# A change to a kernel

A Trainium2 kernel in raw Bass. Each change is traced through the code before it is run; then its result is given, and at the end why.

## The inputs

From the reference program:

~~~python
D_MODEL = 1024
BATCH = 1
SEQ = 512
DEPTH = 2
N_MIXERS = 2
N_META = 16
N_HEADS = 8
HEAD_DIM = D_MODEL // (2 * N_HEADS)
V_DIM = 2 * HEAD_DIM
CONV_WIDTH = 3
CONV_GROUPS = 8
D_FF = 4 * D_MODEL
Q_BLOCK = 128
RMS_EPS = 1e-6
N_ATTN_LAYERS = (DEPTH + 1) // 2
N_CONV_LAYERS = DEPTH // 2
DEPTH_2 = 1
CHUNK = 64
D_MIX = D_MODEL
D_POOL = D_MIX // 2
POOL_WINDOWS = (2, 4, 8, 16)
N_POOL_GROUPS = len(POOL_WINDOWS)
POOL_GROUP = D_POOL // N_POOL_GROUPS
D_RWKV = D_MIX - D_POOL
RWKV_HEAD = 64
N_RWKV_HEADS = D_RWKV // RWKV_HEAD
DECAY_LORA = 64
AAA_LORA = 64
D_SHIFT = 3 * D_RWKV + DECAY_LORA + AAA_LORA
D_IN = 2 * D_POOL + D_SHIFT + D_RWKV
NORM_EPS = 1e-6
GN_EPS = 64e-5
_drawn_inputs = setup_inputs
def setup_inputs(seed=0):
    out = dict(first_inputs(seed))
    for name, value in second_inputs(seed + 1).items():
        if name != "x":
            out[name + "_2"] = value
    return out
def setup_inputs(seed=0):
    import zlib
    import numpy as np
    out = dict(_drawn_inputs(seed))
    spreads = {}
    factors = {'pool_scale_2': 7.931,
     'a0_2': 6.386,
     'k_k_2': 21.71,
     'k_a_2': 3.415,
     'gn_gain_2': 6.109,
     'gn_bias_2': 28.195}
    for name, (base, spread) in spreads.items():
        noise = np.random.default_rng([zlib.crc32(name.encode()), seed]).standard_normal(out[name].shape)
        drawn = base * np.exp(spread * noise) if base else spread * noise
        out[name] = __import__('jax').numpy.asarray(drawn.astype(out[name].dtype))
    for name, factor in factors.items():
        out[name] = (out[name] * factor).astype(out[name].dtype)
    return out
~~~

## The kernel

This version passes the check below. Parts that the changes do not touch are left out, as marked.

~~~python
from contextlib import ExitStack
import math
import numpy as np
import concourse.bass as bass
from concourse import mybir
F32 = mybir.dt.float32
F32R = mybir.dt.float32r
ACT = mybir.ActivationFunctionType
ALU = mybir.AluOpType
P = 128
D = 1024
KT = D // P
META, SEQ = 16, 512
TOK = META + SEQ
HEADS = 8
CW = 3
# ... lines 17 to 21 left out
NEED = (META - (CW - 1), TOK)
# ... lines 23 to 29 left out
V_A0, V_KK, V_KA, V_RK, V_GG, V_GB, V_FG = (V_W0 + 4 * i for i in range(1, 8))
V_END = V_FG + 8
C_IDENT, C_ONES, C_DIST = 0, P, 2 * P
C_BLK = C_DIST + TOK
# ... lines 34 to 36 left out
C_END = C_PFIX + 4 * 16
HD = 64
CH = 64
SUB = 16
NCH = SEQ // CH
PAIRS = 4
# ... lines 43 to 56 left out
def part(cols, half=None):
    return where(cols)[0] if half is None else [where(cols)[0][half]]
# ... lines 59 to 92 left out
def program(nc, xT, vecs, consts, mats, weights, out):
    NBLK = weights.shape[0]
    with ExitStack() as whole:
        def sb(name, shape, dt=F32, ctx=whole):
            return ctx.enter_context(nc.sbuf_tensor(name, shape, dt))
# ... lines 98 to 101 left out
        con = sb("con", [P, C_END])
        raw = sb("raw", [P, 2, D])
        whi = sb("whi", [P, 4, D], F32R)
        wlo = sb("wlo", [P, 4, D], F32R)
# ... lines 106 to 111 stand in the diff
        warm = sb("warm", [P, 1])
        mat = sb("mat", [P, 2 * SEQ])
# ... lines 114 to 116 left out
        NW = NEED[1] - NEED[0]
        ah = [sb("ah0", [P, KT, NW], F32R, first)]
        al = [sb("al0", [P, KT, NW], F32R, first)]
# ... lines 120 to 164 left out
        BK = sb("BK", [P, PAIRS, NCH, 2, CH], F32, second)
        bonus = sb("bonus", [P, PAIRS, SEQ], F32, second)
        g_end = sb("g_end", [P, PAIRS, NCH], F32, second)
        Sg = sb("Sg", [P, CH], F32, second)
        ET, B8 = (b.rearrange("p (c t) -> p c t", t=CH) for b in (k2[:], z[:, 0, 1:]))
        second.close()
# ... lines 171 to 177 stand in the diff
        PO = whole.enter_context(nc.psum_tensor("PO", [P, BANK], F32))
        PV = whole.enter_context(nc.psum_tensor("PV", [P, BANK], F32))
# ... lines 180 to 185 left out
        block_done = sem("block_done"); tile_out = sem("tile_out")
        x_hi = sem("x_hi"); x_ready = sem("x_ready")
        a_hi = sem("a_hi"); a_ready = sem("a_ready")
# ... lines 189 to 198 left out
        scores_ready = sem("scores_ready"); negs_ready = sem("negs_ready"); prob_ready = sem("prob_ready")
# ... lines 200 to 208 left out
        def S(name):
            if name not in sems:
                sems[name] = sem(name)
            return sems[name]
        def bank(n):
            return (G[0][:, 0:BANK], G[0][:, BANK:], G[1][:, 0:BANK], G[1][:, BANK:], ST[:, 0:BANK], ST[:, BANK:],
                    PO[:], PV[:])[n]
# ... lines 216 to 219 left out
        def col(v, p):
            return vec[:, v + p:v + p + 1]
        HALF = [slice(0, 4), slice(4, 8)]
        ROW = [slice(0, HD), slice(HD, P)]
        B_IN2, B_O2 = 192, 217
        ident = con[:, C_IDENT:C_IDENT + P]
# ... lines 226 to 261 left out
        TURNS = 3 * HEADS + 3
        def tiles(s):
            h, r = divmod(s - 2, 3)
            if not 0 <= h < HEADS:
                return []
            return [5 * h + i for i in ((0, 1), (2, 3), (4,))[r]]
# ... lines 268 to 271 left out
        def turned_head(s):
            h = HEADS - 1 if s == TURNS - 1 else (s - 7) // 3
            return h if (s % 3 == 1 and 0 <= h < HEADS - 1) or s == TURNS - 1 else None
        Z_SLOT = [0] + [i + p for p in range(PAIRS) for i in (1, 5, 9)]
        def feature_step(j):
            p, i = divmod(j - 2, 5)
            return (p, i) if j >= 2 and p < PAIRS else (None, None)
        START = [("gram", 0), ("gram", 1), ("lm", 0), ("lm", 1)]
        CHAIN = [("u", 0)] + [(n, c + d) for c in range(NCH - 1) for n, d in (("s", 0), ("u", 1))]
        NORM = ("y", "mu", "sq", "var", "sd", "rs", "sp", "gn", "bo", "ga")
        TAIL = CHAIN + [(n, 0) for n in NORM]
        HIGH, LOW = {1: 4, 2: 5, 4: 6}, {3: 4, 4: 5, 6: 6}
# ... lines 284 to 290 stand in the diff
            starts = {n + str(g): (n, g) for n, g in START}
            steps = [(system_, 0, *t) for t in START]
            for p in range(PAIRS):
# ... lines 294 to 328 left out
        def _(sp):
            def load_rows(k):
                sp.dma_start(hres[:, k], xT[k * P:(k + 1) * P, :]).then_inc(h_loaded[k], 16)
            def load_first(b):
                sp.dma_start(raw[:, b], weights[b]).then_inc(w_loaded[b], 16)
            sp.dma_start(vec[:, 0:V_SUBLN], vecs[:, 0:V_SUBLN]).then_inc(vec_loaded, 16)
            load_rows(0)
            load_first(0)
            sp.dma_start(con[:, 0:C_DIST], consts[:, 0:C_DIST]).then_inc(con_loaded, 16)
# ... lines 338 to 340 left out
            sp.dma_start(vec[:, V_SUBLN:], vecs[:, V_SUBLN:]).then_inc(vec2_loaded, 16)
            sp.dma_start(con[:, C_DIST:C_BLK], consts[:, C_DIST:C_BLK]).then_inc(dist_loaded, 16)
# ... lines 343 to 406 left out
        def _(act):
            def split(b, s):
                if isinstance(b, int):
                    if b >= NBLK:
                        return
                    act.wait_ge(w_loaded[s % 2], 16 * (b // 2 + 1))
                    if b >= 4:
                        act.wait_ge(block_done, b - 3)
                nc.scalar.activation(whi[:, s], raw[:, s % 2], ACT.Copy).then_inc(hi_ready, 1)
# ... lines 416 to 427 left out
            def stat_root(s, cols, half=None):
# ... lines 429 to 435 left out
                nc.scalar.activation(rms[:, tokens(cols, half)], ST[:, pieces[0][2]:pieces[-1][3]], ACT.Sqrt,
                                     scale=1.0 / D if s % 2 else 1.0 / (32 * D), bias=eps_t[:, 0:1])\
# ... lines 438 to 543 left out
            def turned_weights(t):
# ... lines 545 to 552 left out
                nc.scalar.activation(aT[0:META, t % 2, 0, 0:rows], mb[0:META, m0:m0 + rows], ACT.Copy).then_inc(at_copied, 1)
# ... lines 554 to 566 left out
            def exponentials(n):
                rows, w = queries(n % 5)[1], span(n % 5)
                for c in range(2):
                    act.wait_ge(negs_ready, 2 * n + c + 1)
                    if n >= 2:
                        act.wait_ge(at_ready, n - 1)
                    nc.scalar.activation(prob[0:rows, n % 2, c, 0:w], negs[0:rows, n % 2, c, 0:w], ACT.Exp, scale=-1.0,
                                         bias=nmax[0:rows, c, n:n + 1], accum_out=den[0:rows, c, n:n + 1])\
                        .then_inc(prob_ready, 1)
            def head_high(h):
                act.wait_ge(ot_ready, h + 1)
                nc.scalar.activation(ah[0][:, h, :], ST[:, where(NEED)[1]], ACT.Copy, scale=gsub[:, 0:1]).then_inc(a_hi, 1)
# ... lines 579 to 583 left out
            for s in range(TURNS):
                prev, cur = tiles(s - 1), tiles(s)
                if cur and s % 3 == 0:
# ... lines 587 to 589 left out
                        act.wait_ge(o_ready, 5 * (h - 1))
                    nc.scalar.activation(vtok[:, h % 2, 1:5, :], G[1][:, BANK:].rearrange("p (j v) -> p j v", v=P), ACT.Copy)\
                        .then_inc(v_copied, 1)
# ... lines 593 to 599 stand in the diff
                        exponentials(n)
                    for t in prev:
                        turned_weights(t)
                    for n in cur[1:]:
                        exponentials(n)
                else:
                    for k, t in enumerate(prev):
                        turned_weights(t)
                        if k < len(cur):
# ... lines 609 to 614 stand in the diff
                    for t in prev:
                        attended(t)
                elif s % 3 == 1 and prev:
                    attended(prev[1])
                if s % 3 == 1 and s < 24:
                    h = s // 3
                    if h >= 2:
                        act.wait_ge(negs_ready, 10 * (h - 1))
# ... lines 623 to 630 left out
            for j in range(KT):
# ... lines 632 to 635 left out
                nc.scalar.activation(ah[1][:, j, 0:SEQ], m[:, j, 2:2 + SEQ], ACT.Copy).then_inc(a_hi, 1)
            post_squares(B_CO, 2, OUT, 1, 2)
            mlp(1, OUT, 3, (2, 0))
            for j in range(25):
                split(B_IN2 + j + HELD, (B_IN2 + j) % 4)
                p, i = feature_step(j)
                if j == 1:
                    act.wait_ge(S("shifted"), 1)
                    nc.scalar.activation(tw[:], z[0:HD, 0, 1:], ACT.Tanh).then_inc(S("tanh_ready"), 1)
                if i == 0:
                    act.wait_ge(S("ww_ready"), p + 1)
                    if p >= 2:
                        act.wait_ge(S("BK_ready"), 4 * (p - 1))
                    nc.scalar.activation(sgs[p % 2], bank(4), ACT.Sigmoid, bias=col(V_W0, p)).then_inc(S("sg_ready"), 1)
                    act.wait_ge(S("aa_ready"), p + 1)
                    nc.scalar.activation(avs[p % 2], bank(5), ACT.Sigmoid, bias=col(V_A0, p)).then_inc(S("av_ready"), 1)
# ... lines 652 to 654 left out
                    nc.scalar.activation(kn[:], z[:, 1 + p, 1:], ACT.Square, scale=col(V_KK, p)).then_inc(S("ksq_ready"), 1)
                if i == 1:
                    act.wait_ge(S("knorm_sum"), p + 1)
                    nc.scalar.activation(kn[:], bank(6), ACT.Sqrt).then_inc(S("kn_ready"), 1)
                    act.wait_ge(S("cp_ready"), p + 1)
                    nc.scalar.activation(Gt[:], cs[:], ACT.Exp, scale=-DECAY).then_inc(S("Gt_ready"), 1)
                    nc.scalar.activation(Gi[:], cs[:], ACT.Exp, scale=DECAY).then_inc(S("Gi_ready"), 1)
                    nc.scalar.activation(Gp[:], Gp[:], ACT.Exp, scale=-DECAY).then_inc(S("Gp_ready"), 1)
# ... lines 663 to 665 left out
            def copy_out(need, n, done, dst, src):
                act.wait_ge(S(need), n)
                nc.scalar.activation(dst, src, ACT.Copy).then_inc(S(done), 1)
            def system(p, name, g):
# ... lines 670 to 685 left out
                elif name == "td":
                    copy_out("td_ready", n2, "td_out", PB2[:, g, 0], chunks(bank(4 + g)[:, 0:4 * CH]))
                    if g == 1:
                        copy_out("w_ready", p + 1, "w_out", Wm, chunks(bank(0)))
                elif name == "ht":
                    copy_out("ht_ready", n2, "ht_out", B8[:, HALF[g]], chunks(bank(4 + g)[:, 0:4 * CH]))
                elif name == "q":
                    copy_out("q_ready", p + 1, "q_out", BK[:, p, :, 0, :], chunks(bank(4)))
# ... lines 694 to 709 stand in the diff
                if k < 4:
                    act.wait_ge(S("ya_ready"), k + 1)
                else:
                    act.wait_ge(S("yb_ready"), k - 3)
                src = zu[:, k, PAD:] if k < 4 else z[:, 1 + k, 1:]
                nc.scalar.activation(x2h[:, k, :], src, ACT.Copy).then_inc(x_hi, 1)
# ... lines 716 to 729 left out
            for j in range(KT):
# ... lines 731 to 733 left out
                nc.scalar.activation(sq[:, j % 2, 0:SEQ], hres[:, j, META:], ACT.Square).then_inc(psq_ready, 1)
# ... lines 735 to 738 left out
            nc.scalar.activation(rms[:, 0:4], G[0][:, 0:4], ACT.Sqrt, scale=1.0 / D, bias=eps_t[:, 0:1]).then_inc(rms_ready, 1)
            act.wait_ge(S("rstd_spread"), 2)
            nc.scalar.activation(t1[:, 0, 0:SEQ], G[1][:, 0:BANK], ACT.Copy).then_inc(S("rstd_copied"), 1)
        @block.vector
        def _(dve):
            def stat_recip(s, cols, half=None):
                c = tokens(cols, half)
                dve.wait_ge(rms_ready, stat_count(s, half))
                nc.vector.reciprocal(rstd[:, s % 2, c], rms[:, c]).then_inc(rstd_ready, 1)
            def low_x(f, layer, n, k, cols, half=None):
# ... lines 749 to 752 left out
                nc.vector.scalar_tensor_tensor(lo[:, k, o], hres[:, k, c], gain(layer, n, k), hi[:, k, o].bitcast(F32),
                                               ALU.mult, ALU.subtract).then_inc(x_ready, 1)
            def add_square(i, j, cols, half=None):
                c = tokens(cols, half, cols[0])
                dve.wait_ge(psq_ready, POST_SQ * i + half_square(j, half))
                if j == 0:
                    nc.vector.tensor_copy(acc[:, c], sq[:, 0, c]).then_inc(psq_added, 1)
# ... lines 760 to 903 left out
            for a in range(2):
                nc.vector.tensor_tensor_reduce(lamt[:, a, :], lam[:, a, 0, :], lam[:, a, 1, :], 1.0, 0.0, ALU.mult,
                                               ALU.add, lamd[:, a:a + 1]).then_inc(lam_prod, 1)
# ... lines 907 to 923 left out
            def differences(t):
# ... lines 925 to 932 left out
                nc.vector.scalar_tensor_tensor(prob[0:rows, t % 2, 1, 0:w], prob[0:rows, t % 2, 1, 0:w],
                                               coef[0:rows, t:t + 1], prob[0:rows, t % 2, 0, 0:w],
                                               ALU.mult, ALU.add).then_inc(a_done, 1)
            def head_low(h):
                dve.wait_ge(a_hi, h + 1)
                nc.vector.scalar_tensor_tensor(al[0][:, h, :], ST[:, where(NEED)[1]], gsub[:, 0:1],
                                               ah[0][:, h, :].bitcast(F32), ALU.mult, ALU.subtract).then_inc(a_ready, 1)
            for s in range(TURNS):
                cur = tiles(s)
                if s == 2:
                    dve.wait_ge(lam_exp, 1)
# ... lines 944 to 950 stand in the diff
                    q0, rows = queries(i)
                    w = span(i)
                    sh = META + P * 3 - q0
                    dve.wait_ge(bias_ready, h + 1)
                    for c in range(2):
# ... lines 956 to 958 left out
                        nc.vector.tensor_tensor_reduce(negs[0:rows, n % 2, c, 0:w], (G[1], ST)[c][0:rows, score_start(i):score_start(i) + w],
                                                       biasT[0:rows, h % 2, sh:sh + w], -1.0, 3e38, ALU.add, ALU.min,
                                                       nmax[0:rows, c, n:n + 1]).then_inc(negs_ready, 1)
# ... lines 962 to 965 left out
                if s < 24:
                    h, r = divmod(s, 3)
                    dve.wait_ge(block_done, s + 1)
                    nc.vector.scalar_tensor_tensor((qT, kT, vT)[r][:, h % 2, :], qkv_acc(s)[:, pos], 0.125 if r == 0 else 1.0,
# ... lines 970 to 975 stand in the diff
            mlp(0, NEED, 2)
            last_tiles(1, B_MLP[0] + DOWN[3], NEED, B_MLP[0] + DOWN[2], (0, 3), (1, 0))
            def conv_tiles(j):
                return [cb[:, r] for r in range(3)] if j % 2 == 0 else [t1[:, 0, 0:NW], t1[:, 1, 0:NW], sq[:, 0, 0:NW]]
            def conv_tile(n):
                j, r = divmod(n, 3)
                b = B_CI + n
                dve.wait_ge(block_done, b + 1)
# ... lines 984 to 992 left out
            for j in range(KT):
# ... lines 994 to 1001 left out
                nc.vector.tensor_scalar(y, gated[:, 0:SEQ], taps[0], None, ALU.mult).then_inc(conv_step, 1)
# ... lines 1003 to 1007 left out
                nc.vector.tensor_tensor(y, y, own[:, 2:2 + SEQ], ALU.mult).then_inc(conv_step, 1)
                dve.wait_ge(conv_step, 5 * j + 5)
                dve.wait_ge(a_hi, 40 + j + 1)
                nc.vector.tensor_tensor(al[1][:, j, 0:SEQ], y, ah[1][:, j, 0:SEQ].bitcast(F32), ALU.subtract)\
                    .then_inc(a_ready, 1)
# ... lines 1013 to 1020 left out
            def input_tile(j):
                b = B_IN2 + j
                dst = z[:, Z_SLOT[j], 1:] if j < 13 else zu[:, j - 13, PAD:] if j < 17 else gate[:, j - 17]
                dve.wait_ge(block_done, b + 1)
# ... lines 1025 to 1028 left out
            for j in range(25):
# ... lines 1030 to 1032 left out
                if 1 <= j <= 13:
# ... lines 1034 to 1041 left out
                    nc.vector.scalar_tensor_tensor(zi[:, 1:], t1[:, i % 2, PAD:], col(V_MU, Z_SLOT[i]), zi[:, 1:], ALU.mult,
                                                   ALU.add).then_inc(S("shifted"), 1)
# ... lines 1044 to 1051 left out
                if i == 1:
# ... lines 1053 to 1056 left out
                    nc.vector.tensor_tensor(Gp[:], cs[:], sgs[p % 2], ALU.subtract).then_inc(S("cp_ready"), 1)
# ... lines 1058 to 1063 left out
                    nc.vector.scalar_tensor_tensor(k2[:], sgs[p % 2], 1.0, zk, ALU.add, ALU.mult).then_inc(S("k2_ready"), 1)
# ... lines 1065 to 1069 left out
                elif i == 3:
# ... lines 1071 to 1076 left out
                    nc.vector.scalar_tensor_tensor(cs[:], zk, col(V_KK, p), kn[:], ALU.mult, ALU.mult)\
                        .then_inc(S("kk_ready"), 1)
                    nc.vector.tensor_tensor(zr, zr, Gt[:], ALU.mult).then_inc(S("R_ready"), 1)
                    dve.wait_ge(S("kk_ready"), p + 1)
                    nc.vector.scalar_tensor_tensor(zk, cs[:], -1.0, Gp[:], ALU.mult, ALU.mult).then_inc(S("al_ready"), 1)
# ... lines 1082 to 1087 stand in the diff
                    for x in range(2):
                        r = ROW[x]
                        nc.vector.tensor_tensor(BK[r, p, :, x, :], chunks(avs[p % 2][r]), chunks(Gi[r]), ALU.mult)\
                            .then_inc(S("BK_ready"), 1)
                        nc.vector.tensor_tensor(BK[r, p, :, 1 - x, :], chunks(k2[r]), chunks(Gi[r]), ALU.mult)\
                            .then_inc(S("BK_ready"), 1)
            def mask(c0):
                return con[:, c0:c0 + CH].unsqueeze(1).to_broadcast([P, 4, CH])
            def system(p, name, k):
# ... lines 1097 to 1117 left out
                elif name == "turn":
                    dve.wait_ge(S("gram_out"), 12 * (p + 1))
                    for x in range(2):
                        r = ROW[x]
                        eye = con[r, C_IDENT + HD * x:C_IDENT + HD * x + HD].unsqueeze(1).to_broadcast([HD, NCH, CH])
                        nc.vector.tensor_tensor(Ya[r], DL[x][r], eye, ALU.add).then_inc(S("y1_out"), 1)
# ... lines 1124 to 1136 left out
            def tail(p, name, c):
                U = UV[p % 2]
                if name == "u":
                    if c == 0:
                        dve.wait_ge(S("q_out"), p + 1)
                        for x in range(2):
                            nc.vector.tensor_copy(U[x][ROW[x], 0, :], BK[ROW[x], p, 0, 0, :]).then_inc(S("u_out"), 1)
# ... lines 1144 to 1148 left out
                elif name == "s":
# ... lines 1150 to 1153 left out
                            .then_inc(S("s_out"), 1)
                    else:
                        dve.wait_ge(S("sg_out"), (NCH - 2) * p + c)
# ... lines 1157 to 1166 stand in the diff
                elif name == "gn":
                    dve.wait_ge(S("gn_spread"), p + 1)
                    nc.vector.scalar_tensor_tensor(gn_c, gn_c, col(V_GG, p), bank(7), ALU.mult, ALU.mult)\
                        .then_inc(S("yn_ready"), 1)
                elif name == "bo":
                    dve.wait_ge(S("yn_ready"), p + 1)
                    nc.vector.scalar_tensor_tensor(gn_c, gn_c, col(V_GB, p), bonus[:, p], ALU.add, ALU.add)\
                        .then_inc(S("yw_ready"), 1)
                elif name == "ga":
                    dve.wait_ge(S("yw_ready"), p + 1)
                    dve.wait_ge(S("gate_ready"), 5 + p)
                    nc.vector.tensor_tensor(z[:, 5 + p, 1:], gn_c, gate[:, 4 + p], ALU.mult).then_inc(S("yb_ready"), 1)
# ... lines 1179 to 1183 left out
            for steps in (STEPS, ENDS):
                for kind, n, name, g in steps:
# ... lines 1186 to 1198 left out
                    elif kind == mix_:
                        dve.wait_ge(S("mix_ready"), n + 1)
                        dve.wait_ge(S("gate_ready"), n + 1)
                        nc.vector.scalar_tensor_tensor(zu[:, n, PAD:], bank(6 + n % 2), col(V_POOL, n), gate[:, n], ALU.mult,
                                                       ALU.mult).then_inc(S("ya_ready"), 1)
            last_low(KT - 1)
            for j in range(KT):
                if j < OPEN:
                    dve.wait_ge(S("sum_ready"), j + 1)
                else:
                    dve.wait_ge(block_done, B_O2 + j + 1)
                nc.vector.tensor_tensor(hres[:, j, META:], bank(j), hres[:, j, META:], ALU.add).then_inc(tile_out, 1)
# ... lines 1211 to 1213 left out
            nc.vector.reciprocal(rstd[:, 1, 0:4], rms[:, 0:4]).then_inc(rstd_ready, 1)
# ... lines 1215 to 1219 left out
        def _(pe):
# ... lines 1221 to 1255 left out
            last_of = [None]
# ... lines 1257 to 1334 left out
            def last_blocks(i, b0, hi, lo, cols):
# ... lines 1336 to 1343 left out
                for j in range(HELD, KT):
# ... lines 1345 to 1349 left out
                    last_of[0].then_inc(block_done, 1)
            def product(b0, n, ready, first, hi, lo, cols, off, start=None, end=None, skip=0):
                def body(b, j, s, lead=False):
# ... lines 1353 to 1363 left out
                    last_of[0].then_inc(block_done, 1)
# ... lines 1365 to 1386 left out
            def scores(n):
                h, i = divmod(n, 5)
                q0, rows = queries(i)
# ... lines 1390 to 1392 left out
                if n == 0:
                    pe.wait_ge(rms_ready, 1)
# ... lines 1395 to 1401 stand in the diff
                    for c in range(2):
                        f = slice(64 * c, 64 * c + 64)
                        last = nc.tensor.matmul((G[1], ST)[c][0:rows, p0:p0 + k1 - k0], qT[f, h % 2, q0:q0 + rows],
# ... lines 1405 to 1434 left out
            def turn_values(h):
                pe.wait_ge(tile_out, 3 * h + 3)
                pe.wait_ge(negs_ready, 10 * h + 4)
                for j in range(4):
                    nc.tensor.transpose(G[1][:, BANK + P * j:BANK + P * j + P], vT[:, h % 2, META + P * j:META + P * j + P],
                                        ident)
# ... lines 1441 to 1447 stand in the diff
                    if i:
                        last = nc.tensor.transpose(ST[:, p0:p0 + rows], o_sc[:, h % 2, i, :], ident)
                    else:
                        nc.tensor.matmul(ST[:, p0:p0 + rows], o_sc[:, h % 2, i, :], ident[:, 0:rows], start=True, stop=True)
                last.then_inc(ot_ready, 1)
            LAST_TURNS = {(24, 0): (0, 1), (24, 3): (2, 3), (25, 2): (4,), (25, 3): (5,), (26, 3): (6,)}
            def quarter(s, i):
                ks = range(2 * i, 2 * i + 2)
                if s < 24:
# ... lines 1457 to 1461 left out
                    if i == 3:
                        last_of[0].then_inc(block_done, 1)
                elif (s, i) in LAST_TURNS:
                    if i == 0:
                        pe.wait_ge(lo_ready, B_AO + 1)
                        pe.wait_ge(tile_out, B_AO)
                    heads_out(0, LAST_TURNS[s, i])
# ... lines 1469 to 1476 stand in the diff
            pe.wait_ge(con_loaded, 16)
            for k in range(KT):
                pe.wait_ge(x_ready, k + 1)
                if k == 0:
                    pe.wait_ge(hi_ready, 1)
                    some(G[0], 0, [0], xh, xl, 0, part(ALL), range(2))
# ... lines 1483 to 1489 left out
            last_of[0].then_inc(block_done, 1)
# ... lines 1491 to 1498 left out
            last_of[0].then_inc(block_done, 1)
            for s in range(2, TURNS):
                prev, cur = tiles(s - 1), tiles(s)
                if s % 3 == 2:
# ... lines 1503 to 1514 left out
                    if s == TURNS - 1:
                        pe.wait_ge(lo_ready, B_AO + 2)
# ... lines 1517 to 1524 stand in the diff
                    scores(cur[0])
                    quarter(s, 1)
# ... lines 1527 to 1529 left out
                    values(prev[0])
                    turn_weights(prev[1])
# ... lines 1532 to 1538 stand in the diff
                    for n in cur:
                        scores(n)
                    for t in prev[:1]:
                        turn_weights(t)
# ... lines 1543 to 1548 stand in the diff
                        values(prev[1])
            product(B_AO, 8, a_ready, 0, ah[0], al[0], NEED, NEED[0], end=0, skip=2)
            def mlp(layer, cols, i):
# ... lines 1552 to 1561 left out
            for ks in (range(KT - 1), [KT - 1]):
                for j in range(2):
                    if ks[0] == 0:
                        begin(B_CO + j)
                    for k in ks:
                        pe.wait_ge(a_ready, 40 + k + 1)
                        some(G[j], j, [k], ah[1], al[1], OUT[0], block_part(OUT))
                    if ks[0]:
                        last_of[0].then_inc(block_done, 1)
            product(B_CO, 8, a_ready, 40, ah[1], al[1], OUT, OUT[0], end=2, skip=2)
            mlp(1, OUT, 2)
            blk = con[:, C_BLK:C_BLK + P]
            pe.wait_ge(con2_loaded, 16)
            pe.wait_ge(mat_loaded, 16)
            def mm(out_, lhsT, rhs, start=True, stop=True):
                return nc.tensor.matmul(out_, lhsT, rhs, start=start, stop=stop)
            for j in range(25):
                if j == 0:
                    first_blocks(3, B_IN2, x2h, x2l, OUT)
                elif j in (2, 3) or j >= 6:
# ... lines 1582 to 1587 left out
                    last_of[0].then_inc(block_done, 1)
                p, i = feature_step(j)
                if i == 0:
# ... lines 1591 to 1596 left out
                    mm(bank(4), mat[0:HD, ps], tw[:]).then_inc(S("ww_ready"), 1)
                    mm(bank(5), mat[HD:P, ps], z[HD:P, 0, 1:]).then_inc(S("aa_ready"), 1)
                elif i == 1:
# ... lines 1600 to 1602 left out
                    mm(bank(6), blk, kn[:]).then_inc(S("knorm_sum"), 1)
                if i == 1 and p or j == 3 + 5 * PAIRS:
# ... lines 1605 to 1608 left out
                    mm(bank(7), blk, sgs[q % 2]).then_inc(S("bonus_sum"), 1)
# ... lines 1610 to 1614 left out
            def eye(x, c):
                return con[ROW[x], C_IDENT + HD * x:C_IDENT + HD * x + HD]
            def at4(b):
                return lambda x, c: bank(b + c // 4)[ROW[x], CH * (c % 4):CH * (c % 4) + CH]
            def at8(b, swap=False):
                return lambda x, c: bank(b)[ROW[1 - x if swap else x], CH * c:CH * c + CH]
# ... lines 1621 to 1624 left out
            def system(p, name, g):
                n2 = 2 * p + g + 1
                DT = lambda x, c: DL[x][ROW[x], c, :]
                LakT = lambda x, c: DL[x][ROW[1 - x], c, :]
                al = lambda x, c: alpha(p, x, c)
# ... lines 1630 to 1636 stand in the diff
                    for c in range(4 * g, 4 * g + 4):
                        for x in range(2):
                            last = mm(bank(2 * (1 - x) + g)[:, 2 * CH * (c % 4):2 * CH * (c % 4 + 1)]
                                      .rearrange("p (k t) -> p k t", t=CH), BK[ROW[x], p, c].rearrange("p k t -> p (k t)"),
                                      z[ROW[x], 1 + p:6 + p:4, 1 + CH * c:1 + CH * c + CH])
                    last.then_inc(S("gram_ready"), 1)
                elif name == "lm":
                    if p:
                        pe.wait_ge(S(("q_out", "pt_out")[g]), p)
                    both(at4(4), al, lambda x, c: BK[ROW[x], p, c, x, :], g).then_inc(S("lm_ready"), 1)
                elif name == "turn":
                    pe.wait_ge(S("gram_out"), 12 * p + 12)
# ... lines 1649 to 1655 stand in the diff
                    a.then_inc(S("at_turned"), 1)
                elif name == "D2":
                    if p == 0 and g == 0:
                        pe.wait_ge(S("bonus_ready"), PAIRS)
# ... lines 1660 to 1728 left out
            def tail(p, name, c):
                U = UV[p % 2]
                if name == "u" and c:
# ... lines 1732 to 1734 left out
                    for x in range(2):
                        last = mm(bank(6)[ROW[x], 0:CH], BK[ROW[x], p, c, 1, :], state(p, c)[ROW[x]])
                    last.then_inc(S("u_ready"), 1)
                    from_state(p, c)
                elif name == "s":
                    if p == 0 and c == 0:
                        pe.wait_ge(S("ya_ready"), 3)
                    pe.wait_ge(S("u_out"), 2 * (NCH * p + c + 1))
                    for x in range(2):
                        last = mm(bank(6)[ROW[x], CH:2 * CH], BKt[p % 2][x][:, c, :], U[x][:, c, :])
                    last.then_inc(S("s_ready"), 1)
                    if c == 0:
                        if p == 0:
                            pe.wait_ge(S("ya_ready"), 4)
                        else:
                            pe.wait_ge(S("yn_ready"), p)
                    from_chunk(p, c)
# ... lines 1752 to 1762 stand in the diff
                elif name == "sp":
                    pe.wait_ge(S("rs_ready"), p + 1)
                    for t in range(4):
                        for x in range(2):
                            rs = gn_rstd[:, 2 * t + x:2 * t + x + 1].to_broadcast([P, HD])
                            last = mm(bank(7)[ROW[x], P * t:P * t + P], rs, ident)
                    last.then_inc(S("gn_spread"), 1)
            def last_tile(i):
                o, k = O2_TILES[i]
                if i % KT == 0:
                    pe.wait_ge(lo_ready, B_O2 + i // KT + 1)
                if o == 0:
                    pe.wait_ge(x_ready, x_base(5) + k + 1)
                if (o, k) == (0, 0):
                    pe.wait_ge(S("q_out"), PAIRS)
                    pe.wait_ge(S("pt_out"), PAIRS)
                if (o, k) == (OPEN, 0):
                    pe.wait_ge(S("sd_ready"), PAIRS)
                if (o, k) == (KT - 1, 0):
                    pe.wait_ge(S("yn_ready"), PAIRS)
                w, ws = (B_O2 + i // KT) % 4, slice(P * (i % KT), P * (i % KT) + P)
                for q, (wt, xt) in enumerate(((whi, x2h), (whi, x2l), (wlo, x2h))):
                    last = mm(bank(o), wt[:, w, ws], xt[:, k, :], k == 0 and q == 0, k == KT - 1 and q == 2)
                if i % KT == KT - 1:
                    last.then_inc(block_done, 1)
                elif k == KT - 1:
                    last.then_inc(S("sum_ready"), 1)
            for steps in (STEPS, ENDS):
                for kind, n, name, g in steps:
# ... lines 1792 to 1797 left out
                    else:
                        pe.wait_ge(S("pooled"), n + 1)
                        if n >= 2:
                            pe.wait_ge(S("ya_ready"), n - 1)
# ... lines 1802 to 1822 left out
def kernel(**inputs):
# ... lines 1824 to 1829 left out
    mu = layout(a["shift_mu_2"])[:, [12, *range(4, 8), *range(0, 4), *range(8, 12)]]
# ... lines 1831 to 1862 left out
    last = weight_blocks(a["w_out_2"][0])
    last = np.stack([last[o, :, k * P:k * P + P] for o, k in O2_TILES])
# ... lines 1865 to 1875 left out
~~~

## The check

Each version is built for the chip and then run in the instruction-level simulator with its race detector on. The run must end, and the outputs must be finite and agree with the reference within bounds. A version can fail by a data race, a semaphore race, a deadlock, NaN or inf, wrong values, a read of memory that it has not written, or a refusal by the build. The simulator fills memory that was never written with NaN and refuses most reads of bytes that still belong to an earlier tile. The race detector takes semaphore waits and drains, with what follows from them, as order. Queue order serves between TensorE's matmuls and transposes, except in the row-tile case below; on another engine it does not order a compute instruction's write after an earlier compute instruction's read, whatever the distance. It also counts as data races, when nothing orders them, two engines on one PSUM bank and 32-partition quadrant, reads included; two matmuls from different row tiles of one tiling mode into one bank and quadrant; and two Pool instructions in which different Q7 cores both read or both write the same 16 partitions, the cores being counted from each operand's start partition. A wait on an engine's compute instruction covers its earlier compute instructions. Most reads of SBUF or PSUM bytes last written under another tensor's name are refused, padding included.

## Change 1, to the kernel above

~~~diff
--- before.py
+++ after.py
@@ -106,6 +106,7 @@
         sq = sb("sq", [P, 2, TOK])
         acc = sb("acc", [P, TOK])
         rms = sb("rms", [P, TOK])
+        cen = sb("cen", [P, HD])
         rstd = sb("rstd", [P, 2, TOK])
         t1 = sb("t1", [P, 2, TOK])
         eps_t = sb("eps_t", [P, 2])
@@ -171,7 +172,7 @@
         sgs, avs = (sg[:], sq[:, 1, 0:SEQ]), (av[:], sq[:, 0, 0:SEQ])
         at_ = sq[:, 0, 0:SEQ].rearrange("p (c t) -> p c t", t=CH)
         Wm = rstd[:, 1, 0:SEQ].rearrange("p (c t) -> p c t", t=CH)
-        gn_y, gn_sd, gn_c = acc[:, 0:SEQ], rms[:, 0:SEQ], rstd[:, 0, 0:SEQ]
+        gn_sd, gn_c = rms[:, 0:SEQ], rstd[:, 0, 0:SEQ]
         gn_root, gn_rstd = rms[:, SEQ:SEQ + 8], rms[:, SEQ + 8:SEQ + 16]
         G = [whole.enter_context(nc.psum_tensor(f"G{i}", [P, 2 * BANK], F32)) for i in range(2)]
         ST = whole.enter_context(nc.psum_tensor("ST", [P, 2 * BANK], F32))
@@ -284,7 +285,7 @@
         MIXES = {"ht1": 0, "z10": 1, "z11": 2, "z20": 3}
         LATE = ("gn0", "bo0", "ga0")
         PERIOD = ("u0 gn0 D20 D21 s0 turn0 u1 bo0 D40 s1 y20 u2 D41 s2 y21 u3 D80 ga0 y30 D81 s3 y31 u4 bk0 s4 "
-                  "y40 u5 y41 td0 s5 td1 u6 ht0 s6 ht1 u7 z10 z11 y0 z20 z21 mu0 sq0 z30 z31 gram0 q0 var0 sd0 "
+                  "y40 u5 y41 td0 s5 td1 u6 ht0 s6 ht1 u7 z10 z11 y0 sq0 z20 z21 mu0 z30 z31 gram0 q0 var0 sd0 "
                   "rs0 gram1 lm0 pt0 sp0 lm1").split()
         def woven():
             tails = {n + str(g): (n, g) for n, g in TAIL}
@@ -593,7 +594,7 @@
                     nc.scalar.activation(vtok[0:META, h % 2, 0, :], G[1][0:META, 0:P], ACT.Copy).then_inc(v_copied, 1)
                     if h >= 1:
                         head_root(h - 1)
-                if s % 3 == 1 and turned_head(s) is not None:
+                if s % 3 == 1 and turned_head(s) is not None and s < TURNS - 2:
                     head_high(turned_head(s))
                 if s % 3 == 2:
                     for n in cur[:1]:
@@ -609,6 +610,8 @@
                             exponentials(cur[k])
                         if s % 3 == 0 or k == 0:
                             attended(t)
+                        if s == TURNS - 2 and k == 0:
+                            head_high(turned_head(s))
                 if s < 24:
                     split(s + 3, (s + 3) % 4)
                 if s % 3 == 2:
@@ -694,16 +697,14 @@
                 elif name == "pt":
                     copy_out("pt_ready", p + 1, "pt_out", BK[:, p, :, 1, :], chunks(bank(5)))
             def tail(p, name, c):
-                if name == "y":
-                    copy_out("y_ready", p + 1, "yt_out", gn_y, bank(7))
-                elif name == "sq":
-                    act.wait_ge(S("yc_ready"), p + 1)
-                    nc.scalar.activation(gn_sd, gn_c, ACT.Square).then_inc(S("ysq_ready"), 1)
+                if name == "sq":
+                    act.wait_ge(S("y_ready"), p + 1)
+                    nc.scalar.activation(gn_sd, bank(7), ACT.Square).then_inc(S("ysq_ready"), 1)
                 elif name == "u" and 0 < c < NCH - 1:
                     act.wait_ge(S("s_out"), (NCH - 1) * p + c)
                     nc.scalar.activation(Sg[:], state(p, c), ACT.Copy, scale=g_end[:, p, c:c + 1]).then_inc(S("sg_out"), 1)
                 elif name == "sd":
-                    act.wait_ge(S("gn_sum"), 2 * p + 2)
+                    act.wait_ge(S("gn_sum"), p + 1)
                     nc.scalar.activation(gn_root, bank(7)[:, 0:8], ACT.Sqrt, scale=1.0 / HD, bias=eps_t[:, 1:2])\
                         .then_inc(S("sd_ready"), 1)
             def last_high(k):
@@ -944,7 +945,7 @@
                     nc.vector.tensor_scalar(lamd[:, 4:5], lamd[:, 3:4], lamd[:, 2:3], -LAM_INIT, ALU.subtract, ALU.add)\
                         .then_inc(lam_ready, 1)
                     dve.wait_ge(lam_ready, 2)
-                if s % 3 == 1 and turned_head(s) is not None:
+                if s % 3 == 1 and turned_head(s) is not None and s < TURNS - 2:
                     head_low(turned_head(s))
                 for n in cur:
                     h, i = divmod(n, 5)
@@ -970,6 +971,8 @@
                                                    rstd[:, 0, :], ALU.mult, ALU.mult).then_inc(tile_out, 1)
                 for t in cur[1:]:
                     differences(t)
+                if s == TURNS - 2:
+                    head_low(turned_head(s))
             scale_heads(HEADS - 1)
             head_low(HEADS - 1)
             last_tiles(0, B_AO, NEED, None, (0, 1), (0, 2))
@@ -1082,6 +1085,11 @@
                     nc.vector.tensor_tensor(avs[p % 2], cs[:], avs[p % 2], ALU.mult).then_inc(S("bb_ready"), 1)
                 elif i == 4:
                     nc.vector.tensor_copy(g_end[:, p], chunks(Gt[:])[:, :, CH - 1]).then_inc(S("end_ready"), 1)
+                    if p == PAIRS - 1:
+                        for x in range(2):
+                            eye = con[ROW[x], C_IDENT + HD * x:C_IDENT + HD * x + HD]
+                            nc.vector.tensor_scalar(cen[ROW[x]], eye, 1.0 / HD, None, ALU.subtract)\
+                                .then_inc(S("BK_ready"), 1)
                     dve.wait_ge(S("bb_ready"), p + 1)
                     dve.wait_ge(S("R_ready"), p + 1)
                     dve.wait_ge(S("al_ready"), p + 1)
@@ -1157,10 +1165,8 @@
                         nc.vector.scalar_tensor_tensor(state(p, c + 1), bank(6)[:, CH:2 * CH], end, Sg[:], ALU.mult, ALU.add)\
                             .then_inc(S("s_out"), 1)
                 elif name == "mu":
-                    dve.wait_ge(S("yt_out"), p + 1)
-                    dve.wait_ge(S("gn_sum"), 2 * p + 1)
-                    nc.vector.scalar_tensor_tensor(gn_c, bank(7), -1.0 / HD, gn_y, ALU.mult, ALU.add)\
-                        .then_inc(S("yc_ready"), 1)
+                    dve.wait_ge(S("y_ready"), p + 1)
+                    nc.vector.tensor_copy(gn_c, bank(7)).then_inc(S("yc_ready"), 1)
                 elif name == "rs":
                     dve.wait_ge(S("sd_ready"), p + 1)
                     nc.vector.reciprocal(gn_rstd, gn_root).then_inc(S("rs_ready"), 1)
@@ -1395,7 +1401,7 @@
                 else:
                     pe.wait_ge(negs_ready, 2 * n)
                 if i == 4 and h >= 1:
-                    pe.wait_ge(a_ready, h)
+                    pe.wait_ge(a_ready, h if h < HEADS - 1 else h - 1)
                 w = span(i)
                 split = BANK - score_start(i)
                 for k0, k1, p0 in [(0, split, BANK - split), (split, w, BANK)] if split else [(0, w, BANK)]:
@@ -1441,7 +1447,7 @@
                 nc.tensor.transpose(G[1][0:META, 0:P], vT[:, h % 2, 0:META], ident).then_inc(v_turned, 1)
             def turn_head(h, s):
                 pe.wait_ge(osc_ready, 5 * (h + 1))
-                pe.wait_ge(negs_ready, 10 * HEADS if s == TURNS - 1 else 2 * tiles(s)[0])
+                pe.wait_ge(negs_ready, 10 * HEADS if s >= TURNS - 2 else 2 * tiles(s)[0])
                 for i in range(5):
                     q0, rows = queries(i)
                     p0 = q0 + BANK - SPLIT
@@ -1469,8 +1475,19 @@
             def heads_out(j, ks):
                 pe.wait_ge(a_ready, ks[-1] + 1)
                 some(G[j], j, ks, ah[0], al[0], NEED[0], part(NEED))
-                if ks[-1] == HEADS - 1:
-                    last_of[0].then_inc(block_done, 1)
+            def last_head_out():
+                pe.wait_ge(a_hi, HEADS)
+                for j in range(2):
+                    for w in (whi, wlo):
+                        for t0, t1_, p0, p1 in part(NEED):
+                            nc.tensor.matmul(G[j][:, p0:p1], w[:, j, P * (KT - 1):], ah[0][:, KT - 1, t0 - NEED[0]:t1_ - NEED[0]],
+                                             start=False, stop=False)
+                pe.wait_ge(a_ready, HEADS)
+                for j in range(2):
+                    for t0, t1_, p0, p1 in part(NEED):
+                        last = nc.tensor.matmul(G[j][:, p0:p1], whi[:, j, P * (KT - 1):],
+                                                al[0][:, KT - 1, t0 - NEED[0]:t1_ - NEED[0]], start=False, stop=True)
+                    last.then_inc(block_done, 1)
             pe.wait_ge(oss_set, 4)
             for _ in range(14):
                 nc.tensor.matmul(PV[:, 0:P], aT[:, 0, 0], aT[:, 1, 0], start=True, stop=True)
@@ -1517,8 +1534,7 @@
                         pe.wait_ge(negs_ready, 10 * HEADS)
                         heads_out(1, range(HEADS - 1))
                         turn_head(HEADS - 1, s)
-                        for j in range(2):
-                            heads_out(j, [HEADS - 1])
+                        last_head_out()
                 elif s % 3 == 0:
                     turn_values(s // 3 - 1)
                     quarter(s, 0)
@@ -1532,7 +1548,7 @@
                     quarter(s, 3)
                     values(prev[1])
                 else:
-                    if turned_head(s) is not None:
+                    if turned_head(s) is not None and s < TURNS - 2:
                         turn_head(turned_head(s), s)
                     quarter(s, 0)
                     quarter(s, 1)
@@ -1543,6 +1559,8 @@
                     quarter(s, 2)
                     if prev:
                         values(prev[0])
+                        if s == TURNS - 2:
+                            turn_head(turned_head(s), s)
                         turn_weights(prev[1])
                     quarter(s, 3)
                     if prev:
@@ -1630,7 +1648,7 @@
                 halves = range(2)
                 if name == "gram":
                     if p == 0 and g == 0:
-                        pe.wait_ge(S("BK_ready"), 4 * PAIRS)
+                        pe.wait_ge(S("BK_ready"), 4 * PAIRS + 2)
                         pe.wait_ge(tile_out, B_IN2 + 25)
                     elif p:
                         pe.wait_ge(S(("w_out", "bk_out")[g]), (1 + g) * p)
@@ -1649,7 +1667,7 @@
                     pe.wait_ge(S("bonus_ready"), PAIRS)
                     for c in range(NCH):
                         for x in range(2):
-                            v = mm(at8(0, True)(x, c), z[ROW[x], 9 + p, 1 + CH * c:1 + CH * c + CH], eye(x, c))
+                            v = mm(at8(0, True)(x, c), z[ROW[x], 9 + p, 1 + CH * c:1 + CH * c + CH], cen[ROW[x]])
                         for x in range(2):
                             a = mm(at8(1)(x, c), al(x, c), eye(x, c))
                     v.then_inc(S("rv_turned"), 1)
@@ -1752,11 +1770,9 @@
                 elif name == "y":
                     pe.wait_ge(S("u_out"), 2 * NCH * (p + 1))
                     from_chunk(p, NCH - 1).then_inc(S("y_ready"), 1)
-                elif name == "mu":
-                    pe.wait_ge(S("yt_out"), p + 1)
-                    mm(bank(7), blk, gn_y).then_inc(S("gn_sum"), 1)
                 elif name == "var":
                     pe.wait_ge(S("ysq_ready"), p + 1)
+                    pe.wait_ge(S("yc_ready"), p + 1)
                     for t in range(4):
                         last = mm(bank(7)[:, 2 * t:2 * t + 2], gn_sd[:, P * t:P * t + P], con[:, C_BLK:C_BLK + P:HD])
                     last.then_inc(S("gn_sum"), 1)
~~~

### Trace

**Step 1. Hunks in order.**
- H1: new SBUF tensor `cen` [128, 64] fp32.
- H2: alias `gn_y` removed.
- H3: `sq0` moves to directly after `y0` in `PERIOD`; `mu0` stays directly after `z21`.
- H4, H5: ScalarE `head_high(6)` moves inside turn 25, after `attended(prev[0])`.
- H6: ScalarE `y` copy removed; `sq` squares `bank(7)` after `y_ready`; `sd` waits `gn_sum >= p+1`.
- H7, H8: VectorE `head_low(6)` moves to the end of turn 25.
- H9: VectorE writes `cen` in two halves, with two more `BK_ready` increments.
- H10: VectorE `mu` becomes a copy of `bank(7)` to `gn_c` after `y_ready`.
- H11: `scores` wait on `a_ready` lowered for h = 7.
- H12: `turn_head` waits `negs_ready >= 80` from s = 25.
- H13, H14: `last_head_out` replaces `heads_out(j, [7])`.
- H15, H16: TensorE `turn_head(6, 25)` moves after `values(prev[0])`.
- H17: `gram` waits `BK_ready >= 18`.
- H18: `cen` replaces `eye` in the value turn.
- H19: TensorE `mu` matmul removed; `var` also waits `yc_ready`.

**Step 2. Turn numbers.** TURNS = 27. `turned_head(25)` gives (25−7)//3 = 6, and 6 < 7, so head 6. `tiles(24)` has h = 7, r = 1, giving [37, 38]; `tiles(25)` is [39]; `tiles(26)` has h = 8 and is empty.

**Step 3. Does `scores(39)` lose protection of `ST` (H11)?** The scores write `ST` for c = 1, and `head_high` and `head_low` read `ST`. In the new order TensorE runs `scores(39)` before `turn_head(6)`. The last head read out of `ST` is then head 5, at s = 22, whose `head_low` makes `a_ready` 6. The new wait is h − 1 = 6, which matches. For h = 6 the wait stays 6, at `scores(34)` in turn 22, where head 5 is turned.

**Step 4. Does `turn_head(6)` overwrite scores still being read?** It waits `negs_ready >= 80`. Tile 39 brings the count to 2·39 + 2 = 80, so both VectorE reads of the last scores are complete. `head_high(6)` waits `ot_ready >= 7` and `head_low(6)` waits `a_hi >= 7`, so the two reads of `ST` are serial.

**Step 5. Is there a cycle in turn 25?** ScalarE runs `turned_weights(37)`, `exponentials(39)`, `attended(37)`, `head_high(6)`, `turned_weights(38)`. TensorE runs `scores(39)`, `turn_weights(37)`, `quarter(25, 2)`, `values(37)`, `turn_head(6)`, `turn_weights(38)`, `quarter(25, 3)`.
- `quarter(25, 2)` needs `a_ready >= 5` and `quarter(25, 3)` needs 6; both were reached by turn 22.
- `turn_head(6)` needs the negs of tile 39, which VectorE issues in turn 25 ahead of `head_low(6)`.
- `quarter(26, 3)` needs `a_ready >= 7`, which comes at the end of VectorE's turn 25.
- `cur[1:]` is empty at s = 25. The lines for `differences(39)` and for `osc_ready >= 35` are left out.

The printed waits form no cycle.

**Step 6. `turn_head(7)` against the reads of head 6.** `heads_out(1, range(7))` waits `a_ready >= 7` before `turn_head(7, 26)` is issued. That covers `head_low(6)`, and through `a_hi` also `head_high(6)`.

**Step 7. `last_head_out`.** `a_hi >= 8` orders the reads of `ah[0][:, 7]`, and `a_ready >= 8` orders the reads of `al[0][:, 7]`. B_AO is 24 (`s < 24` blocks precede it), so the weight slots are 0 and 1, equal to j. `lo_ready >= B_AO + 2` is waited earlier in turn 26. The products are whi·hi, wlo·hi and whi·lo, as in `last_tile`. All use `start=False` on groups opened by `heads_out`. `block_done` still gains 2.

**Step 8. `cen` and `BK_ready`.** Both operands start at partition 0 for x = 0 and at 64 for x = 1, in fp32 SBUF, which is legal on VectorE. Pairs 0 to 2 give 12 increments, `cen` gives 13 and 14, and pair 3 gives 15 to 18.
- ScalarE waits `4*(p-1)`, that is 4 and 8, below the insertion.
- `gram` waits 18, which covers both `cen` writes. TensorE's `turn` comes after that wait, so `cen` is written under its own name before its first read.
- All increments come from VectorE instructions, so each value has one meaning.
- Other waits on `BK_ready`, if any, are left out. One at 16 would now cover less.
- Growth is 256 bytes a partition; the total cannot be formed.

**Step 9. Values.** `cen` is I − 1/64, so the turned values lose their mean over the 64 channels. The state and `y` are linear in the values along that axis, so `y` should arrive centred and Σy²/64 is the variance. Whether every use of v passes through this turn is in lines left out. `gn_sum` now gains one per pair, from `var`, and `sd` waits p + 1, which agrees.

**Step 10. Waits removed with H6, H10 and H19.** The old chain on `bank(7)` was serial:
- TensorE `y`, then the ScalarE copy (`y_ready`);
- TensorE `mu` (`yt_out`), then VectorE `mu` (`gn_sum`);
- ScalarE `sq` (`yc_ready`, SBUF only), then TensorE `var` (`ysq_ready`).

The waits on `yt_out`, on `gn_sum >= 2p+1`, and ScalarE's wait on `yc_ready` are gone. `var` now waits for both `ysq_ready` and `yc_ready`, so its write of `bank(7)[:, 0:8]` follows both readers.

**Step 11. Are the two readers ordered with each other?**
- ScalarE: `act.wait_ge(S("y_ready"), p + 1)`, then `activation(gn_sd, bank(7), ACT.Square)`.
- VectorE: `dve.wait_ge(S("y_ready"), p + 1)`, then `tensor_copy(gn_c, bank(7))`.

Both read all of `PV`, on all four quadrants, and neither waits on the other directly. The Trainium skill, "PSUM — Partial Sum Buffer", states that two engines on one bank and quadrant collide, a ScalarE read with a VectorE read included. The check counts that pair as a race. Only an indirect order could close it.

**Step 12. Does the weave give that order?** The sequence is `z11 y0 sq0 z20 z21 mu0 z30`. To order `mu0` after `sq0`, VectorE must wait in `z20` or `z21`, directly or through TensorE, on a ScalarE instruction issued at or after `sq0`. By the check's rule, such a wait covers the earlier square.
- The printed ScalarE `system` branches are `td`, `ht`, `q` and `pt`, and none lies between `sq0` and `mu0`.
- ScalarE lines 670 to 685 and VectorE lines 1097 to 1117 and 1124 to 1136 are left out, so the handling of `z2` is not visible.
- A ScalarE copy at `z20` closes the pair only if TensorE or VectorE waits on it before `mu0`. `z20` and `z21` are the halves g = 0 and g = 1 of one stage. No printed line makes one half wait on the other's copy.
- In `ENDS`, the last pair runs its tail from a list that is also left out. `NORM` is unchanged and reads `y, mu, sq`, adjacent, with no system step of a later pair to sit between them. If `ENDS` follows that order, nothing separates the two reads for p = 3.

The reverse order needs ScalarE to wait before `sq`, directly or through another engine, on a VectorE instruction issued at or after `mu`; the direct wait, on `yc_ready`, was deleted.

**Step 13. `gn_sd` and `gn_c` reuse.** `sq` writes `rms[:, 0:512]`, last read by `var` of pair p − 1. TensorE's `y_ready` of pair p follows that matmul, so it is ordered. `mu` writes `gn_c`, last read by `ga` of pair p − 1 on VectorE. The printed `y_ready` chain carries `yn_ready`, not `yb_ready`, but the old `mu` had no direct wait for this either; any covering wait lies in lines left out.

**Step 14. Forecast.** The attention reordering closes on `negs_ready >= 80`, `a_ready >= 6` and `a_ready >= 7`. The `cen` path closes on `BK_ready >= 18`. The open fault is Step 11: ScalarE `sq` and VectorE `mu` both read `bank(7)` after the same `y_ready`, and no printed wait orders them. A hidden chain through `z20` and `z21` could save pairs 0 to 2, but the last pair is less likely to have one. The expected result is a PSUM bank conflict reported as a data race, first at pair 0 or else at pair 3.

Verdict before the run: it fails with a data race (chance of passing: 27 in 100).

### Result

The version failed with a data race.

~~~text
PsumBankConflict: PSUM bank conflict (core 0): DVE READ(PV) and the earlier Activation READ(PV) both use PSUM bank 7, partitions 0-31, and nothing orders them: the earlier instruction is Activation instruction #923 and engine DVE is only synchronized with Activation instructions through #922.
Prior Instruction I-2867 : ACT Activation wait:S[y_ready]>=1 out=[dt.float32@rms_set:[[528, 128], [1, 512]]] in=[dt.float32@PV_set:[[512, 128], [1, 512]], 0, 1, 0] func=ActivationFunctionType.Square  update:S[ysq_ready]++1
Current Instruction I-6025 : DVE TensorCopy wait:S[y_ready]>=1 out=[dt.float32@rstd_set:[[1056, 128], [1, 512]]] in=[dt.float32@PV_set:[[512, 128], [1, 512]]]  update:S[yc_ready]++1
~~~

## Trying a fix

Step 11 names this fault: #923 is ScalarE's `sq` at `y_ready` 1, and VectorE's `mu`, waiting on the same count, is synchronized only through #922. `mu` must wait for `ysq_ready` at p + 1; this follows the new `PERIOD` order and covers every pair.

~~~diff
--- before.py
+++ after.py
@@ -1167,4 +1167,5 @@
                 elif name == "mu":
                     dve.wait_ge(S("y_ready"), p + 1)
+                    dve.wait_ge(S("ysq_ready"), p + 1)
                     nc.vector.tensor_copy(gn_c, bank(7)).then_inc(S("yc_ready"), 1)
                 elif name == "rs":
~~~

`sq` adds one to `ysq_ready` per pair, so p + 1 makes the bank reads serial. `sq` waits only for `y_ready`, so the new wait closes no printed cycle, even if `mu` stands first in `ENDS`. The next `sq` follows `var`, which waits for `yc_ready`, so the count is safe. A later fault hidden by the first, perhaps in values or a left-out `BK_ready` wait, is the remaining risk; passing is likely. Chance of passing: 84 in 100.

The patched version passed the check.

The run confirms that one wait on `ysq_ready` orders the two readers, and that no later fault or left-out `BK_ready` wait fails the check; it was not run on a chip. The patch cures the fault. It gives up only the overlap of square and copy, which the bank does not allow; the centring by `cen` and the removed `mu` matmul stay. No other printed place needs mending.

## Why change 1 failed

Any two engines that access one PSUM bank and 32-partition quadrant need an order between them, two reads included. The rule comes from the check; the Trainium skill, "PSUM — Partial Sum Buffer", agrees and reports that on trn2 a ScalarE read overlapping a VectorE read raises `PSUM_COLLISION` and mostly returns wrong data. Before the change, ScalarE `sq` read `gn_c` in SBUF after `yc_ready`, behind VectorE's read of the bank. A chip would be harmed whenever the two reads overlap (not run).

The trace in hindsight. Step 11 decided it. Step 12 rested on left-out lines and left open a hidden chain through `z20` and `z21`. The message settles that for pair 0, so the guess about `ENDS` was not needed.

Steps 5, 8, 9 and 13 also rested partly on left-out lines. The failing run had gone past turn 25 without a deadlock, which settled the doubt in Step 5. It stopped at pair 0 and left Steps 9 and 13 open. The patched version keeps the `mu` write of `gn_c`, the `cen` path and the moved head 6, and it passed, so no such doubt was a fault under this check. Step 13 is wrong that the `y_ready` chain does not cover `ga` and that any covering wait lies in left-out lines: the printed `y` waits on VectorE's `u_out`, and in `PERIOD` `ga0` stands before the last of those, `u7`, so that wait covers the `ga` of the pair before.

To carry over. When a change shortens a serial chain so that two engines may access one PSUM bank and quadrant after the same semaphore, check that waits order the two accesses, directly or through another engine. Two reads need this order too, even of different bytes.
